# Two modulated transformer layers with attention, convolution, pooling and gated branches

A Trainium2 kernel in Tile, and a series of changes to it. Each change is traced through the code, then its result is given.

Apart from `make_identity`, the kernel does not issue its instructions as it traces them: the `_Rec` wrappers record each operation with an estimated cost into a `Plan`, over Python loops for two layers. `order` builds dependencies from overlapping tile regions, models the slots of every SBUF and PSUM tag, and list-schedules the five queues by key and by earliest start. `replay` then emits the operations sorted by planned start, with manual dependencies that hold each engine's order and the order of first writes per tag, while Tile adds the semaphores. Most matmuls use float32r high and low parts and accumulate in PSUM tiles of the tags "mm" and "s"; most transposes go through the small `pst` tiles. Weights stream through "wr" and "w" tiles, and the wide intermediates live in tags such as "pd", "h", "g" and "x".

## The inputs

The reference program's inputs, by name, type and shape:

~~~text
x: float32 [1, 512, 1024]
c: float32 [1, 1024]
ctx: float32 [1, 256, 1024]
c_ctx: float32 [1024]
w_mod: float32 [2, 1024, 6144]
b_mod: float32 [2, 6144]
g_norm1: float32 [2, 1024]
g_norm2: float32 [2, 1024]
w_in: float32 [2, 1024, 8352]
gq_a: float32 [2, 64]
gk_a: float32 [2, 64]
lam_a: float32 [2, 4, 64]
g_sub_a: float32 [2, 128]
g_cq: float32 [2, 384]
w_uq: float32 [2, 384, 768]
g_ckv: float32 [2, 256]
w_ukv: float32 [2, 256, 1024]
gq_b: float32 [2, 96]
gk_b: float32 [2, 96]
w_pool: float32 [2, 4, 128, 128]
s_pool: float32 [2, 512]
w_conv: float32 [2, 3, 512]
w_branch: float32 [2, 4, 512, 1024]
w_o: float32 [2, 1024, 1024]
w_ff1: float32 [2, 1024, 4096]
w_ff2: float32 [2, 4096, 1024]
~~~

## The kernel

This version passes the check below. Parts that the changes do not touch are left out, as marked.

~~~python
import math
from contextlib import ExitStack
import concourse.bass as bass
import concourse.tile as tile
from concourse import mybir
from concourse.masks import make_identity
from concourse._compat import with_exitstack
F32 = mybir.dt.float32
F32R = mybir.dt.float32r
I32 = mybir.dt.int32
AF = mybir.ActivationFunctionType
ALU = mybir.AluOpType
AX = mybir.AxisListType
DEPTH = 2
CT = 256
T = 768
EPS = 1e-6
C_BM, C_G1, C_G2, C_SP, C_WC, C_GCQ, C_GCKV, C_GS, NCOL = 0, 48, 56, 64, 68, 80, 83, 85, 86
R_GQA, R_GKA, R_GQB, R_GKB, R_LAM, NROW = 0, 64, 128, 224, 320, 576
LEAD = ({'A': (0.0, 0.95)},) * 2
NG = (32, 32)
FS = ((1, 1, 4, 4, 4, 4, 4, 4, 4, 4, 4, 4, 4, 4, 4),) * 2
class _Rec:
    def __init__(self, plan, eng, real):
        self.plan, self.eng, self.real = plan, eng, real
    def __getattr__(self, meth):
        def f(*a, **k):
            self.plan.rec(self.eng, getattr(self.real, meth), meth, a, k)
        return f
class Plan:
    ENG = ('PE', 'ACT', 'DVE', 'POOL', 'SP')
    def __init__(self):
        self.ops = []
        self.keys = []
        self.phase_ops = {}
        self.base = 0.0
        self.stream = 'B'
    def rec(self, eng, fn, meth, a, k):
        i = len(self.ops)
        ap0 = k['out'] if 'out' in k else a[0]
        outs = [ap0] + ([k['accum_out']] if k.get('accum_out') is not None else [])
        ins = [x for x in a[(0 if 'out' in k else 1):] if isinstance(x, bass.AP)]
        ins += [v for n, v in k.items() if n not in ('out', 'accum_out') and isinstance(v, bass.AP)]
        cost = self.cost(eng, meth, outs[0], ins, k)
        self.ops.append([eng, fn, a, k, cost, outs, ins])
        self.keys.append(0.0)
        self.phase_ops.setdefault(self.stream, []).append(i)
    def flush(self, span=None, lead=None):
        tot = {s: sum(self.ops[i][4] for i in o if self.ops[i][0] == 'PE') for s, o in self.phase_ops.items()}
        all_ = sum(tot.values())
        for s, o in self.phase_ops.items():
            t = 0.0
            f = all_ / max(tot[s], 1.0)
            off, sc = (lead or {}).get(s, (0.0, 1.0))
            for i in o:
                self.keys[i] = self.base + off * all_ + sc * t * f
                if self.ops[i][0] == 'PE':
                    t += self.ops[i][4]
        self.base += all_
        self.phase_ops = {}
        self.stream = 'B'
    @staticmethod
    def free(ap):
        n = 1
        for _, c in ap.ap[1:]:
            n *= c
        return n
    def cost(self, eng, meth, out, ins, k):
        n = self.free(out)
        if eng == 'PE':
            if meth == 'transpose':
                return 109.0 if n > 64 else 60.0
            if ins[0].dtype == F32R:
                return n / 2.4 + 3 if n >= 256 else 4 * n / 2.4
            return max(853.0, 4 * n / 2.4)
        if eng == 'ACT':
            psum = any(x.space == bass.MemoryType.PSUM for x in ins[:1])
            c = 0.833 * n + (52 if psum else 94)
            c += 93.0 * (len(ins) - 1) + (93.0 if k.get('accum_out') is not None else 0)
            return c
        if eng == 'DVE':
            psum = any(x.space == bass.MemoryType.PSUM for x in ins) or out.space == bass.MemoryType.PSUM
            if meth == 'tensor_reduce':
                return 1.04 * self.free(ins[0]) + 69
            if meth == 'reciprocal':
                return 6.4 * n + 69
            if meth == 'tensor_tensor':
                return 1.04 * n + 69
            if meth == 'scalar_tensor_tensor':
                return 1.04 * n + 69 + 60 * (len(ins) - 2)
            return (1.04 if psum else 0.52) * n + 69 + 60 * (len(ins) - 1)
        if eng == 'POOL':
            return 1.0 * n + 80
        return 500.0
    @staticmethod
    def region(ap):
        t = ap.tensor
        dims = list(ap.ap)
        if ap.space == bass.MemoryType.DRAM:
            hi = ap.offset + sum((c - 1) * s for s, c in dims) + 1
            return 0, 1, ap.offset, hi
        pitch = 1
        for d in t.shape[1:]:
            pitch *= d
        p0, f0 = divmod(ap.offset, pitch)
        f1 = f0 + sum((c - 1) * s for s, c in dims[1:]) + 1
        if ap.space == bass.MemoryType.PSUM:
            f0, f1 = f0 // 512 * 512, (f1 + 511) // 512 * 512
        return p0, p0 + dims[0][1], f0, f1
    def order(self):
        import heapq
        ops, n = self.ops, len(self.ops)
        preds = [set() for _ in range(n)]
        acc = {}
        tiles = {}
        for i, (eng, fn, a, k, cost, outs, ins) in enumerate(ops):
            touched = set()
            for w, aps in ((0, ins), (1, outs)):
                for ap in aps:
                    t = ap.tensor
                    if not hasattr(t, 'tag'):
                        continue
                    nm_ = t.name
                    r = self.region(ap)
                    ws, rs = acc.setdefault(nm_, ([], []))
                    for (q0, q1, g0, g1, j) in ws:
                        if q0 < r[1] and r[0] < q1 and g0 < r[3] and r[2] < g1 and j != i:
                            preds[i].add(j)
                    if w:
                        for (q0, q1, g0, g1, j) in rs:
                            if q0 < r[1] and r[0] < q1 and g0 < r[3] and r[2] < g1 and j != i:
                                preds[i].add(j)
                    if nm_ not in touched:
                        touched.add(nm_)
                        if nm_ not in tiles:
                            dram = ap.space == bass.MemoryType.DRAM
                            tiles[nm_] = [None if dram else t.tag, t.tag_meta.bufs if not dram else 0, i, 0]
                        tiles[nm_][3] += 1
                        if tiles[nm_][2] != i:
                            preds[i].add(tiles[nm_][2])
            for ap in ins:
                if hasattr(ap.tensor, 'tag'):
                    acc[ap.tensor.name][1].append((*self.region(ap), i))
            for ap in outs:
                if hasattr(ap.tensor, 'tag'):
                    ws, rs = acc[ap.tensor.name]
                    r = self.region(ap)
                    if eng == 'PE':
                        ws[:] = [x for x in ws if not (x[:4] == r)]
                    ws.append((*r, i))
        succ = [[] for _ in range(n)]
        for i in range(n):
            for j in preds[i]:
                succ[j].append(i)
        npred = [len(p) for p in preds]
        tagq, tagfree, first = {}, {}, {}
        optiles = [[] for _ in range(n)]
        for nm_, (tag, bufs, f, c) in tiles.items():
            if tag is None:
                continue
            if tag not in tagq:
                tagq[tag] = []
                tagfree[tag] = [0.0] * bufs
            tagq[tag].append((f, nm_))
            first.setdefault(f, []).append(nm_)
        self.alloc = {i: [tiles[x][0] for x in v] for i, v in first.items()}
        for tag in tagq:
            tagq[tag].sort()
            tagq[tag].reverse()
        for i, (eng, fn, a, k, cost, outs, ins) in enumerate(ops):
            s = set(ap.tensor.name for ap in outs + ins if hasattr(ap.tensor, 'tag'))
            optiles[i] = [x for x in s if tiles[x][0] is not None]
        left = {nm_: v[3] for nm_, v in tiles.items()}
        lastuse = {}
        ready_t = [0.0] * n
        E = {e: j for j, e in enumerate(self.ENG)}
        fut = [[] for _ in self.ENG]
        rdy = [[] for _ in self.ENG]
        tf = [0.0] * len(self.ENG)
        dma_free = 0.0
        res = []
        def try_slots(i):
            while first.get(i):
                nm_ = first[i][-1]
                tag = tiles[nm_][0]
                q = tagq[tag]
                if q[-1][1] != nm_ or not tagfree[tag]:
                    return False
                t = heapq.heappop(tagfree[tag])
                ready_t[i] = max(ready_t[i], t)
                q.pop()
                first[i].pop()
                if q and tagfree[tag]:
                    wake.append(q[-1][0])
            return True
        wake = []
        depok = [False] * n
        def enqueue(i):
            depok[i] = True
            if try_slots(i):
                heapq.heappush(fut[E[ops[i][0]]], (ready_t[i], i))
        def drain():
            while wake:
                j = wake.pop()
                if depok[j] and first.get(j):
                    if try_slots(j):
                        heapq.heappush(fut[E[ops[j][0]]], (ready_t[j], j))
        for i in range(n):
            if npred[i] == 0:
                enqueue(i)
        drain()
        done = 0
        while done < n:
            best, be = None, -1
            for e in range(len(self.ENG)):
                if rdy[e]:
                    c = tf[e]
                elif fut[e]:
                    c = max(tf[e], fut[e][0][0])
                else:
                    continue
                if best is None or c < best:
                    best, be = c, e
            if be < 0:
                stuck = [(t, q[-1]) for t, q in tagq.items() if q and not tagfree[t]]
                raise RuntimeError(f'planner stuck at {done}/{n}: {stuck[:8]}')
            while fut[be] and fut[be][0][0] <= best:
                _, i = heapq.heappop(fut[be])
                heapq.heappush(rdy[be], (self.keys[i], i))
            _, i = heapq.heappop(rdy[be])
            eng, cost = ops[i][0], ops[i][4]
            start = best
            tf[be] = start + cost
            fin = start + cost
            if eng == 'SP':
                b = 4 * self.free(ops[i][5][0]) * ops[i][5][0].ap[0][1]
                dma_free = max(dma_free, fin + 650) + b / 360.0
                fin = dma_free + 900
            res.append((start, i))
            done += 1
            for j in succ[i]:
                je = ops[j][0]
                if je == eng:
                    lat = {'PE': 0.0, 'SP': 0.0, 'DVE': 127.0}.get(eng, 143.0)
                else:
                    lat = 0.0 if eng == 'SP' else (362.0 if je == 'PE' else 200.0 if je == 'ACT' or eng == 'PE' else 152.0)
                if fin + lat > ready_t[j]:
                    ready_t[j] = fin + lat
                npred[j] -= 1
                if npred[j] == 0:
                    enqueue(j)
            for nm_ in optiles[i]:
                lastuse[nm_] = max(lastuse.get(nm_, 0.0), fin)
                left[nm_] -= 1
                if left[nm_] == 0:
                    tag = tiles[nm_][0]
                    heapq.heappush(tagfree[tag], lastuse[nm_] + 150.0)
                    if tagq[tag]:
                        wake.append(tagq[tag][-1][0])
            drain()
        self.model_time = max(tf)
        return res
    def replay(self, tc):
        res = sorted(self.order())
        prev = {}
        self.names = {}
        info = mybir.DependencyInfo(mybir.DependencyClass.NoSync, mybir.DependencyReason.DATA)
        for _, i in res:
            eng, fn, a, k = self.ops[i][:4]
            ins = fn(*a, **k).ins
            self.names[i] = ins.name
            if eng in prev:
                tc.add_manual_dep(ins, prev[eng][1], info, reason="engine order")
            prev[eng] = (eng, ins.name)
            for tag in self.alloc.get(i, ()):
                if tag in prev and prev[tag][0] != eng:
                    tc.add_manual_dep(ins, prev[tag][1], info, reason="slot order")
                prev[tag] = (eng, ins.name)
@with_exitstack
def tile_block(ctx, tc, xT, ccol, wmod, cols, rows, wqkv, wcq, wckv, wuq, wukv, wpool,
               wdense, wbr, wo, wff1, wff2, rope_a, rope_b, edges, out):
    nc = tc.nc
    plan = Plan()
    V, S, PE = _Rec(plan, 'DVE', nc.vector), _Rec(plan, 'ACT', nc.scalar), _Rec(plan, 'PE', nc.tensor)
    G, SP = _Rec(plan, 'POOL', nc.gpsimd), _Rec(plan, 'SP', nc.sync)
    def pool(name, bufs=1, **kw):
        return ctx.enter_context(tc.tile_pool(name=name, bufs=bufs, **kw))
    cpool = pool("const")
    hpool = pool("h", 16)
    gpool = pool("g", 24)
    xpool = pool("x", 8)
    wrp = pool("wr", 2)
    wpl = pool("w", 6)
    epool = pool("e", 3)
    tpool = pool("tmp", 4)
    pdp = pool("pd", 3)
    stp = pool("st", 12)
    nwp = pool("nw", 2)
    dpool = pool("d", 1, space=bass.MemoryType.DRAM)
    pmm = pool("pmm", 2, space=bass.MemoryType.PSUM)
    psp = pool("psp", 1, space=bass.MemoryType.PSUM)
    ptp = pool("ptp", 1, space=bass.MemoryType.PSUM)
    uid = [0]
    def nm(s):
        uid[0] += 1
        return f"{s}_{uid[0]}"
    def g_tile(shape=(128, T), n="g"):
        return gpool.tile(list(shape), F32R, tag="g", name=nm(n))
    def tmp(shape=(128, 800), n="tmp"):
        return tpool.tile(list(shape), F32, tag="tmp", name=nm(n))
    def xt_tile(dt=F32, shape=(128, T), n="xx"):
        return xpool.tile(list(shape), dt, tag="x", name=nm(n))
    def st(n=16):
        return stp.tile([128, n], F32, tag="st" + plan.stream, name=nm("st"))
    def mm():
        return pmm.tile([128, 1024], F32, tag="mm", name=nm("mm"))
    def pst(cols_):
        return ptp.tile([128, cols_], F32, tag="pt" + plan.stream, name=nm("pst"))
    def wload(src, n, in_g=False):
        raw = wrp.tile([128, n], F32, tag="wr", name=nm("wr"))
        SP.dma_start(raw, src)
        if in_g:
            hi = g_tile((128, n), "wgh")
            lo = g_tile((128, n), "wgl")
        else:
            hi = wpl.tile([128, n], F32R, tag="w", name=nm("wh"))
            lo = wpl.tile([128, n], F32R, tag="w", name=nm("wl"))
        S.activation(hi, raw, AF.Copy)
        V.tensor_tensor(out=lo, in0=raw, in1=hi, op=ALU.subtract)
        return hi, lo
    def split_to(hi, lo, src):
        S.activation(hi, src, AF.Copy)
        V.tensor_tensor(out=lo, in0=src, in1=hi, op=ALU.subtract)
    def rsqrt(ss, n, scale):
        nw = nwp.tile([128, 4, 16], F32, tag="nw" + plan.stream, name=nm("nw"))
        v, y, t, h = (nw[:, i, :n] for i in range(4))
        for a, b, s_ in ([(0, n, scale)] if isinstance(scale, float) else scale):
            V.tensor_scalar(nw[:, 0, a:b], ss[:, a:b], s_, EPS, op0=ALU.mult, op1=ALU.add)
        V.tensor_scalar(y.bitcast(I32), v.bitcast(I32), -0.5, 1597463007.0, op0=ALU.mult, op1=ALU.add)
        for _ in range(3):
            V.tensor_tensor(out=t, in0=y, in1=y, op=ALU.mult)
            V.scalar_tensor_tensor(out=h, in0=t, scalar=-0.5, in1=v, op0=ALU.mult, op1=ALU.mult)
            V.scalar_tensor_tensor(out=y, in0=h, scalar=1.5, in1=y, op0=ALU.add, op1=ALU.mult)
        return y
    ident = cpool.tile([128, 128], F32, name="ident")
    make_identity(nc, ident)
    ones = cpool.tile([128, 128], F32, name="ones")
    G.memset(ones, 1.0)
    ctile = cpool.tile([128, DEPTH, NCOL], F32, name="ctile")
    SP.dma_start(ctile, cols)
    TA = cpool.tile([128, 4, 6, 64], F32, name="TA")
    TB = cpool.tile([128, 4, 6, 32], F32, name="TB")
    gno = cpool.tile([128, 64], F32, name="gno")
    neglam = cpool.tile([128, 1], F32, name="neglam")
    krope = cpool.tile([128, 6, 32], F32, name="krope")
    edge = cpool.tile([128, 4, 2, 8], F32, name="edge")
    SP.dma_start(edge, edges)
    mods = [cpool.tile([128, 48, 2], F32, name=f"mod{l}") for l in range(DEPTH)]
    def col(l, c, n=1):
        return ctile[:, l, c:c + n]
    silu = cpool.tile([128, 8, 2], F32, name="silu")
    def make_silu():
        SP.dma_start(silu, ccol)
        th = st(16)
        thv = th.rearrange("p (a b) -> p a b", b=2)
        S.activation(thv, silu, AF.Tanh, scale=0.5)
        V.tensor_scalar(thv, thv, 0.5, 0.5, op0=ALU.mult, op1=ALU.add)
        V.tensor_tensor(out=silu, in0=silu, in1=thv, op=ALU.mult)
    def mod_bias(l, ch, nv):
        m = mods[l][:, 8 * ch:8 * ch + 8, 0:nv]
        V.tensor_tensor(out=m, in0=m, in1=col(l, C_BM + 8 * ch, 8).unsqueeze(2).to_broadcast([128, 8, nv]), op=ALU.add)
    def mod_chunk_pe(l, ch):
        ps = mm()
        for kt in range(8):
            raw = wpl.tile([128, 1024], F32, tag="w", name=nm("wm"))
            SP.dma_start(raw, wmod[l, kt * 128:(kt + 1) * 128, ch * 1024:(ch + 1) * 1024])
            for h in range(2):
                PE.matmul(ps[0:2, h * 512:(h + 1) * 512], lhsT=silu[:, kt, :], rhs=raw[:, h * 512:(h + 1) * 512],
                          start=(kt == 0), stop=(kt == 7))
        row = wrp.tile([128, 1024], F32, tag="wr", name=nm("mrow"))
        S.activation(row[0:2, :], ps[0:2, :], AF.Copy)
        pt = pst(16)
        for j in range(8):
            PE.transpose(pt[:, 2 * j:2 * j + 2], row[0:2, j * 128:(j + 1) * 128], ident[0:2, 0:2])
        V.tensor_tensor(out=mods[l][:, 8 * ch:8 * ch + 8, :], in0=pt.rearrange("p (a b) -> p a b", b=2),
                        in1=col(l, C_BM + 8 * ch, 8).unsqueeze(2).to_broadcast([128, 8, 2]), op=ALU.add)
    def mod_chunk(l, ch):
        nv = 2 if l < DEPTH - 1 or ch < 2 else 1
        acc = [wpl.tile([128, 1024], F32, tag="w", name=nm("macc")) for _ in range(nv)]
        for kt in range(8):
            raw = wrp.tile([128, 1024], F32, tag="wr", name=nm("wm"))
            SP.dma_start(raw, wmod[l, kt * 128:(kt + 1) * 128, ch * 1024:(ch + 1) * 1024])
            for v in range(nv):
                if kt == 0:
# ... lines 395 to 400 left out
        for v in range(nv):
            for h in range(2):
                pt = pst(512)
                for j in range(4):
                    PE.transpose(pt[:, j * 128:(j + 1) * 128], acc[v][:, (4 * h + j) * 128:(4 * h + j + 1) * 128], ident)
                V.tensor_reduce(mods[l][:, 8 * ch + 4 * h:8 * ch + 4 * h + 4, v],
                                pt.rearrange("p (a b) -> p a b", b=128), axis=AX.X, op=ALU.add)
# ... lines 408 to 410 left out
    def mod_step(n=1):
        for _ in range(n):
            while modq:
                if next(modq[0], 0) == 0:
                    modq.pop(0)
                    continue
                break
    def segs(full):
        return ([(0, CT, 1)] if full else []) + [(CT, T, 0)]
    def dense(ps, wh, wl, col0, acts, full):
        n = len(acts)
        for kt in range(n):
            ah, al = acts[kt]
            for i, (w, a) in enumerate(((wh, ah), (wh, al), (wl, ah))):
                for c0, c1, _ in segs(full):
                    PE.matmul(ps[:, CT + c0:CT + c1], lhsT=w[:, kt, col0:col0 + 128], rhs=a[:, c0:c1],
                              start=(kt == 0 and i == 0), stop=(kt == n - 1 and i == 2))
    def acc_square(x_t, ss, first, full):
        c0 = 0 if full else CT
        if first:
            S.activation(ss[:, c0:], x_t[:, c0:T], AF.Square)
        else:
            sq = tmp()
            S.activation(sq[:, c0:T], x_t[:, c0:T], AF.Square)
            V.tensor_tensor(out=ss[:, c0:], in0=ss[:, c0:], in1=sq[:, c0:T], op=ALU.add)
    def modnorm(l, x_t, ss, c_g, m0, full):
# ... lines 437 to 443 left out
        pss = psp.tile([128, 1024], F32, tag="s", name=nm("pss"))
        for j in range(t0, 6):
            PE.transpose(pss[:, j * 128:(j + 1) * 128], ss[:, j * 128:(j + 1) * 128], ident)
        sst = st()
        V.tensor_reduce(sst[:, t0:6], pss[:, t0 * 128:T].rearrange("p (a b) -> p a b", b=128), axis=AX.X, op=ALU.add)
# ... lines 449 to 453 left out
        R = mm()
        for c0, c1, _ in segs(full):
            PE.matmul(R[:, CT + c0:CT + c1], lhsT=ones, rhs=dg[:, c0 // 128:c1 // 128, :].rearrange("p a b -> p (a b)"),
                      start=True, stop=True)
        res = []
        for d in range(8):
            hi = hpool.tile([128, T], F32R, tag="h", name=nm("hh"))
            lo = hpool.tile([128, T], F32R, tag="h", name=nm("hl"))
# ... lines 462 to 465 left out
            for c0, c1, v in segs(full):
                sh = mods[l][:, 8 * m0 + d, v:v + 1]
                S.activation(hi[:, c0:c1], t[:, c0:c1], AF.Identity, bias=sh)
                V.scalar_tensor_tensor(out=lo[:, c0:c1], in0=t[:, c0:c1], scalar=sh, in1=hi[:, c0:c1].bitcast(F32),
                                       op0=ALU.add, op1=ALU.subtract)
            res.append((hi, lo))
        return res
    def tables(l):
        rw = tmp((128, NROW), "rw")
        SP.dma_start(rw, rows[l:l + 1, :].partition_broadcast(128))
        ra = tmp((128, 2, 6, 64), "ra")
        SP.dma_start(ra, rope_a)
        rb = tmp((128, 2, 6, 32), "rb")
        SP.dma_start(rb, rope_b)
        V.tensor_scalar(rw[:, R_GQA:R_GQA + 64], rw[:, R_GQA:R_GQA + 64], 0.125, None, op0=ALU.mult)
        V.tensor_scalar(rw[:, R_GQB:R_GQB + 96], rw[:, R_GQB:R_GQB + 96], float(96 ** -0.5), None, op0=ALU.mult)
        for i, r0 in enumerate((R_GQA, R_GKA)):
            def bc(o, n):
                return rw[:, r0 + o:r0 + o + n].unsqueeze(1).to_broadcast([128, 6, n])
# ... lines 485 to 488 left out
            def bc(o, n):
                return rw[:, r0 + o:r0 + o + n].unsqueeze(1).to_broadcast([128, 6, n])
# ... lines 491 to 502 left out
    def tokmm(ps, off, n, h, w, tt, passes_w):
        nk = len(h)
        sl = slice(tt * 128, tt * 128 + 128)
        for kt in range(nk):
            hh, hl = h[kt]
            wh, wl = w(kt)
            for i, (a, b) in enumerate(((hh, wh), (hh, wl), (hl, wh))):
                PE.matmul(ps[:, off:off + n], lhsT=a[:, sl], rhs=b, start=(kt == 0 and i == 0),
                          stop=(kt == nk - 1 and i == 2))
    def chunk_w(l, c):
        us = []
        for k in range(2):
            hi, lo = wload(wqkv[l, c, k], 1024)
            us.append((hi.rearrange("p (k c) -> p k c", c=256), lo.rearrange("p (k c) -> p k c", c=256)))
        return lambda kt: (us[kt // 4][0][:, kt % 4, :], us[kt // 4][1][:, kt % 4, :])
    def halves(x_only):
        return [(2, 3), (4, 5)] if x_only else [(0, 1, 2), (3, 4, 5)]
    def a_qk(l, h1, hp, isk):
        w = chunk_w(l, (2 if isk else 0) + hp)
        res = [(g_tile(n="qkh"), g_tile(n="qkl")) for _ in range(2)]
        GC, GS = TA[:, 2 * isk], TA[:, 2 * isk + 1]
        for tl in halves(l == DEPTH - 1 and not isk):
            n = len(tl)
            ps = mm()
            for j, tt in enumerate(tl):
                tokmm(ps, j * 256, 256, h1, w, tt, None)
            N = n * 256
# ... lines 530 to 541 left out
            def v4(x, a=0, b=64):
                return x[:, :N].rearrange("p (n g f) -> p n g f", g=4, f=64)[:, :, :, a:b]
            def tb(x, a=0, b=64):
                return x[:, t0:t0 + n, a:b].unsqueeze(2).to_broadcast([128, n, 4, b - a])
# ... lines 546 to 549 left out
            for hd in range(2):
                pt = pst(n * 128)
                for j in range(n):
                    PE.transpose(pt[:, j * 128:(j + 1) * 128], o[:, j * 256 + hd * 128:j * 256 + hd * 128 + 128], ident)
                split_to(res[hd][0][:, t0 * 128:(t0 + n) * 128], res[hd][1][:, t0 * 128:(t0 + n) * 128], pt)
        return res
    def a_v(l, h1, hp):
        w = chunk_w(l, 4 + hp)
        res = [[None, None], [None, None]]
        for hf, tl in enumerate(halves(False)):
            ps = mm()
            for j, tt in enumerate(tl):
                tokmm(ps, j * 256, 256, h1, w, tt, None)
            for hd in range(2):
                v = g_tile((128, 3, 2, 128), "va")
                src = ps[:, :768].rearrange("p (n c) -> p n c", c=256)[:, :, hd * 128:(hd + 1) * 128]
                split_to(v[:, :, 0, :], v[:, :, 1, :], src)
                res[hd][hf] = v
        return res
    def scores(qh, ql, kh, kl, pr, t, nk):
        ps = psp.tile([128, 1024], F32, tag="s", name=nm("sc"))
        for i, (a, b) in enumerate(((qh, kh), (qh, kl), (ql, kh))):
            for c0, c1 in ((0, min(nk, 512)), (512, nk)):
                if c1 > c0:
                    PE.matmul(ps[:, c0:c1], lhsT=a[pr, t * 128:t * 128 + 128], rhs=b[pr, c0:c1],
                              start=(i == 0), stop=(i == 2))
        return ps
    def softmax_exp(ps, nk, s_, i):
        V.tensor_reduce(s_[:, i:i + 1], ps[:, :nk], axis=AX.X, op=ALU.max, negate=True)
        e = epool.tile([128, T], F32, tag="e", name=nm("e"))
        S.activation(e[:, :nk], ps[:, :nk], AF.Exp, bias=s_[:, i:i + 1], accum_out=s_[:, i + 2:i + 3])
        return e
    def a_attn(l, q, k, v, head, ydr):
# ... lines 583 to 586 left out
        for t in range(t0, 6):
# ... lines 588 to 601 left out
            for b0 in range(0, nt, 3):
                bn = min(3, nt - b0)
                pt = pst(bn * 128)
                for b in range(bn):
                    PE.transpose(pt[:, b * 128:(b + 1) * 128], es[0][:, (b0 + b) * 128:(b0 + b + 1) * 128], ident)
                pv = pt.rearrange("p (a b) -> p a b", b=128)
                split_to(ph[:, b0:b0 + bn, :], pl[:, b0:b0 + bn, :], pv)
            po = pst(256)
            for kt in range(nt):
                rhs = v[kt // 3][:, kt % 3].rearrange("p a b -> p (a b)")
                PE.matmul(po, lhsT=ph[:, kt, :], rhs=rhs, start=(kt == 0), stop=False)
                PE.matmul(po, lhsT=pl[:, kt, :], rhs=rhs, start=False, stop=(kt == nt - 1))
            S.activation(ob[:, t, :], po[:, 128:256], AF.Copy)
            V.tensor_tensor(out=ob[:, t, :], in0=po[:, 0:128], in1=ob[:, t, :], op=ALU.add)
# ... lines 616 to 624 left out
        for b0 in range(t0, 6, 3 if t0 == 0 else 2):
            bn = 3 if t0 == 0 else 2
            pt = pst(bn * 128)
            for b in range(bn):
                PE.transpose(pt[:, b * 128:(b + 1) * 128], ob[:, b0 + b, :], ident)
            V.tensor_scalar(yt[:, b0 * 128:(b0 + bn) * 128], pt, col(l, C_GS), 1.0 - li, op0=ALU.mult, op1=ALU.mult)
        SP.dma_start(ydr[0][head][:, t0 * 128:T], yt[:, t0 * 128:T])
    def rope_b_apply(dst, u, n, g, tab, t0, rbuf):
        GC, GS = TB[:, 2 * tab], TB[:, 2 * tab + 1]
        def tb(x, a, b):
            return x[:, t0:t0 + n, a:b].unsqueeze(2).to_broadcast([128, n, g, b - a])
        V.tensor_tensor(out=rbuf[:, :, :, 0:16], in0=u[:, :, :, 16:32], in1=tb(GS, 0, 16), op=ALU.mult)
        V.tensor_tensor(out=rbuf[:, :, :, 16:32], in0=u[:, :, :, 0:16], in1=tb(GS, 16, 32), op=ALU.mult)
        V.tensor_tensor(out=u, in0=u, in1=tb(GC, 0, 32), op=ALU.mult)
        V.tensor_tensor(out=dst, in0=u, in1=rbuf, op=ALU.add)
    def b_latent(l, h1):
# ... lines 641 to 647 left out
        for p in range(1 if last else 0, 3):
            ps = mm()
            for j in range(2):
                tokmm(ps, j * 512, 384, h1, lambda kt: uq[kt], 2 * p + j, None)
# ... lines 652 to 659 left out
            for f in range(3):
                pt = pst(256)
                for j in range(2):
                    PE.transpose(pt[:, j * 128:(j + 1) * 128], sc[:, j, f * 128:(f + 1) * 128], ident)
                c0 = p * 256
                S.activation(cq[f][0][:, c0:c0 + 256], pt, AF.Copy, scale=col(l, C_GCQ + f))
# ... lines 666 to 673 left out
        for p in range(3):
            ps = mm()
            for j in range(2):
                tokmm(ps, j * 512, 288, h1, lambda kt: us[kt], 2 * p + j, None)
# ... lines 678 to 689 left out
            for f in range(2):
                pt = pst(256)
                for j in range(2):
                    PE.transpose(pt[:, j * 128:(j + 1) * 128], sc[:, j, f * 128:(f + 1) * 128], ident)
                c0 = p * 256
                S.activation(ckv[f][0][:, c0:c0 + 256], pt, AF.Copy, scale=col(l, C_GCKV + f))
# ... lines 696 to 698 left out
    def b_q(l, cq, g):
        last = l == DEPTH - 1
        w = []
        for k0, kn in ((0, 2), (2, 1)):
            hi, lo = wload(wuq[l, g, :, k0 * 384:(k0 + kn) * 384], kn * 384)
            for k in range(kn):
                w.append((hi[:, k * 384:(k + 1) * 384], lo[:, k * 384:(k + 1) * 384]))
        res = [(g_tile(n="bqh"), g_tile(n="bql")) for _ in range(4)]
        for p in range(1 if last else 0, 3):
            ps = mm()
            for j in range(2):
                tokmm(ps, j * 512, 384, cq, lambda kt: w[kt], 2 * p + j, None)
# ... lines 711 to 720 left out
            def rb(a, n):
                return r[:, a:a + 8].rearrange("p (n h) -> p n h", h=4).unsqueeze(3).to_broadcast([128, 2, 4, n])
# ... lines 723 to 726 left out
            for h2 in range(2):
                pt = pst(512)
                for hh in range(2):
                    for j in range(2):
                        PE.transpose(pt[:96, hh * 256 + j * 128:hh * 256 + (j + 1) * 128], qn[:, j, 2 * h2 + hh, :], ident)
                for hh in range(2):
                    q_ = res[2 * h2 + hh]
                    split_to(q_[0][:96, p * 256:(p + 1) * 256], q_[1][:96, p * 256:(p + 1) * 256],
                             pt[:96, hh * 256:(hh + 1) * 256])
        return res
    def b_kv(l, ckv, hp):
        hi, lo = wload(wukv[l, hp // 2, :, (hp % 2) * 512:(hp % 2 + 1) * 512], 512)
        def w(kt):
            return hi[:, kt * 256:(kt + 1) * 256], lo[:, kt * 256:(kt + 1) * 256]
        res = [(g_tile(n="bkh"), g_tile(n="bkl")) for _ in range(2)]
        vt = [g_tile((128, 6, 2, 64), "bv") for _ in range(2)]
        for hf, tl in enumerate(halves(False)):
            ps = mm()
            for j, tt in enumerate(tl):
                tokmm(ps, j * 256, 256, ckv, w, tt, None)
# ... lines 747 to 761 left out
            for hd in range(2):
                pt = pst(384)
                for j in range(3):
                    PE.transpose(pt[:96, j * 128:(j + 1) * 128], kn[:, 2 * j + hd, :], ident)
# ... lines 766 to 798 left out
    def dunit(l, ct):
        hi, lo = wload(wdense[l, ct], 1024)
        return hi.rearrange("p (k c) -> p k c", c=128), lo.rearrange("p (k c) -> p k c", c=128)
    def pad_segs(full, a, b):
        return ([(0, CT, a)] if full else []) + [(CT, T, b)]
    def pool_branch(l, h1, g, ydr):
# ... lines 805 to 808 left out
        s_ = pdp.tile([128, 800], F32, tag="pd", name=nm("pool"))
# ... lines 810 to 836 left out
        dh = wpl.tile([128, T], F32R, tag="w", name=nm("dh"))
        dl = wpl.tile([128, T], F32R, tag="w", name=nm("dl"))
# ... lines 839 to 849 left out
    def conv_branch(l, h1, i, ydr):
# ... lines 851 to 860 left out
        u = pdp.tile([128, 800], F32, tag="pd", name=nm("cu"))
# ... lines 862 to 869 left out
        def wc(k):
            return col(l, C_WC + 4 * k + i)
# ... lines 872 to 880 left out
    def gate_unit(l, h1, n, d, gdr):
        full = l < DEPTH - 1
        c0 = 0 if full else CT
        wh, wl = dunit(l, 16 + 8 * n + d)
        ps = mm()
        dense(ps, wh, wl, 0, h1, full)
        gt = pdp.tile([128, T], F32, tag="pd", name=nm("gt"))
        S.activation(gt[:, c0:], ps[:, CT + c0:1024], AF.Tanh, scale=0.5)
        if gdr is None:
            return gt
        SP.dma_start(gdr[n][d][:, c0:], gt[:, c0:])
# ... lines 892 to 894 left out
    ss = pdp.tile([128, T], F32, tag="pd", name="ss0")
# ... lines 896 to 903 left out
    for l in range(DEPTH):
        full = l < DEPTH - 1
        c0 = 0 if full else CT
        ydr = [[dpool.tile([2, 128, T] if n == 1 else [128, T], F32, tag=f"y{l}{n}{k}", name=f"y{l}{n}{k}") for k in range(4)]
               for n in range(4)]
        gdr = [[dpool.tile([128, T], F32, tag=f"g{l}{n}{k}", name=f"g{l}{n}{k}") for k in range(8)] for n in range(4)]
        h1 = modnorm(l, x_cur, ss, C_G1, 0, True)
        if l > 0:
            x_src = []
            for d in range(8):
                dt_ = dpool.tile([128, T], F32, tag=f"xs{l}{d}", name=f"xs{l}{d}")
# ... lines 915 to 924 left out
        def do_fill(i):
            while fill and (nfill - len(fill)) < nfill * sum(slots[:i + 1]) / sum(slots):
                fill.pop(0)()
                mod_step()
# ... lines 929 to 959 left out
        for ni, n in enumerate(order):
# ... lines 961 to 974 left out
            for dp in range(4):
# ... lines 976 to 978 left out
                for dd in range(2):
                    d = 2 * dp + dd
                    if (n, d) in early:
                        gt = pdp.tile([128, T], F32, tag="pd", name=nm("gt"))
# ... lines 983 to 1005 left out
        ss = pdp.tile([128, T], F32, tag="pd", name=nm("ss"))
# ... lines 1007 to 1019 left out
        def ff1(f):
            hi, lo = wload(wff1[l, f], 1024)
            ps = mm()
            dense(ps, hi.rearrange("p (k c) -> p k c", c=128), lo.rearrange("p (k c) -> p k c", c=128), 0, h2, full)
            a = tmp()
            S.activation(a[:, c0:T], ps[:, CT + c0:1024], AF.Relu)
            S.activation(a[:, c0:T], a[:, c0:T], AF.Square)
            ah = g_tile(n="ah")
            al = g_tile(n="al")
            split_to(ah[:, c0:], al[:, c0:], a[:, c0:T])
            acts[f] = (ah, al)
            mod_step()
        ss = None if not full else pdp.tile([128, T], F32, tag="pd", name=nm("ss"))
# ... lines 1033 to 1062 left out
def _prep(i):
    import numpy as np
    def A(k):
        return np.asarray(i[k], dtype=np.float32)
    def c(a):
        return np.ascontiguousarray(a)
# ... lines 1069 to 1073 left out
    def colify(a):
        return a.reshape(DEPTH, -1, 128).transpose(2, 0, 1)
# ... lines 1076 to 1084 left out
    def unit(a, n):
        return c(a.reshape(DEPTH, 8, 128, n, 128).transpose(0, 3, 2, 1, 4)).reshape(DEPTH, n, 128, 1024)
# ... lines 1087 to 1091 left out
    def rope(rot):
        n = rot // 4
        row = np.repeat(np.arange(8, dtype=np.float32), 64)
        cl = np.tile(np.arange(64, dtype=np.float32), 8)
        inv = (np.float32(10000.0) ** (-np.arange(n, dtype=np.float32) / n)).astype(np.float32)
        ang = np.concatenate([row[:, None] * inv, cl[:, None] * inv], axis=-1).astype(np.float32)
        cs, sn = np.cos(ang.astype(np.float64)), np.sin(ang.astype(np.float64))
        cos = np.concatenate([np.ones((CT, rot)), np.concatenate([cs, cs], 1)], 0)
        sin = np.concatenate([np.zeros((CT, rot)), np.concatenate([-sn, sn], 1)], 0)
        return c(np.stack([cos, sin]).astype(np.float32).reshape(2, 6, 128, rot).transpose(2, 0, 1, 3))
# ... lines 1102 to 1110 left out
_ORDER = ['xT', 'ccol', 'wmod', 'cols', 'rows', 'wqkv', 'wcq', 'wckv', 'wuq', 'wukv', 'wpool', 'wdense', 'wbr', 'wo',
          'wff1', 'wff2', 'rope_a', 'rope_b', 'edges']
def build(nc, shapes):
    import concourse.tile as _tile
    args = [nc.dram_tensor(f"in_{k}_dram", list(shapes[k]), F32, kind="ExternalInput").ap() for k in _ORDER]
    o = nc.dram_tensor("out_0_dram", [8, 128, 512], F32, kind="ExternalOutput").ap()
    with _tile.TileContext(nc, schedule_with_timeline_sim=True) as tc:
        tile_block(tc, *args, o)
def kernel(**inputs):
    import numpy as _np
    import concourse.bacc as _bacc
    from concourse.bass_utils import run_bass_kernel_spmd as _run
    d = _prep(inputs)
    nc = _bacc.Bacc("TRN2", target_bir_lowering=False, num_devices=1, dynamic_dma_scratch_size=1024)
    build(nc, {k: v.shape for k, v in d.items()})
    r = _run(nc, [{f"in_{k}_dram": d[k] for k in _ORDER}], core_ids=[0])
    y = r.results[0]["out_0_dram"]
    return _np.ascontiguousarray(_np.asarray(y).reshape(1024, 512).T).reshape(1, 512, 1024)
~~~

## The check

Each version is built for the chip and then run in the instruction-level simulator with its race detector on. The run must end, and the outputs must be finite and agree with the reference within bounds. A version can fail by a data race (a PSUM bank conflict among them), a semaphore race, a deadlock, NaN or inf, wrong values, a read of memory that it has not written, or a refusal by the build. The simulator fills memory that was never written with NaN and refuses most reads of bytes that still belong to an earlier tile. Tile gives a tile its slot at its first write; tiles of one tag take their slots in the order in which the code first writes them, while other ready work may be reordered; a deadlock over slots is found when the kernel is built.

## Change 1, to the kernel above

~~~diff
--- before.py
+++ after.py
@@ -241,9 +241,9 @@
             for j in succ[i]:
                 je = ops[j][0]
                 if je == eng:
-                    lat = {'PE': 0.0, 'SP': 0.0, 'DVE': 127.0}.get(eng, 143.0)
+                    lat = {'PE': 0.0, 'SP': 0.0}.get(eng, 60.0)
                 else:
-                    lat = 0.0 if eng == 'SP' else (362.0 if je == 'PE' else 200.0 if je == 'ACT' or eng == 'PE' else 152.0)
+                    lat = 0.0 if eng == 'SP' else (360.0 if je == 'PE' else 180.0)
                 if fin + lat > ready_t[j]:
                     ready_t[j] = fin + lat
                 npred[j] -= 1
@@ -263,12 +263,10 @@
     def replay(self, tc):
         res = sorted(self.order())
         prev = {}
-        self.names = {}
         info = mybir.DependencyInfo(mybir.DependencyClass.NoSync, mybir.DependencyReason.DATA)
         for _, i in res:
             eng, fn, a, k = self.ops[i][:4]
             ins = fn(*a, **k).ins
-            self.names[i] = ins.name
             if eng in prev:
                 tc.add_manual_dep(ins, prev[eng][1], info, reason="engine order")
             prev[eng] = (eng, ins.name)
@@ -299,7 +297,7 @@
     dpool = pool("d", 1, space=bass.MemoryType.DRAM)
     pmm = pool("pmm", 2, space=bass.MemoryType.PSUM)
     psp = pool("psp", 1, space=bass.MemoryType.PSUM)
-    ptp = pool("ptp", 1, space=bass.MemoryType.PSUM)
+    ptp = pool("ptp", 2, space=bass.MemoryType.PSUM)
     uid = [0]
     def nm(s):
         uid[0] += 1
@@ -315,7 +313,9 @@
     def mm():
         return pmm.tile([128, 1024], F32, tag="mm", name=nm("mm"))
     def pst(cols_):
-        return ptp.tile([128, cols_], F32, tag="pt" + plan.stream, name=nm("pst"))
+        if plan.stream == 'B':
+            return mm()[:, 0:cols_]
+        return ptp.tile([128, cols_], F32, tag="pt", name=nm("pst"))
     def wload(src, n, in_g=False):
         raw = wrp.tile([128, n], F32, tag="wr", name=nm("wr"))
         SP.dma_start(raw, src)
~~~

The change gives stream B's `pst` tiles slices of `mm` tiles, puts all other `pst` tiles under one two-buffer tag "pt", alters the planner's latency constants, and drops `self.names`. Two things are to be checked: whether the two "mm" slots suffice for stream B's transposes while other `mm` tiles are live, and whether everything that used `pst` or `self.names` works with what remains.

`mm()` draws from `pmm`, two slots of 1024 fp32, and `order` grants a tag's slots in recorded order through `tagq`. In the printed users, such as `b_q`, at most one `ps` is live, and each `pt` is filled and read before the next `pst` call. `mod_chunk_pe` copies `ps` into `row` before its `pt` is written. That is one `ps` and one `pt`, two tiles for two slots, so the oldest unfinished operation finds a slot. `replay` keeps its engine and slot chains, and every wait points backward in the planned list.

`mm()[:, 0:cols_]` starts on a bank, and the largest printed request, `pst(512)`, is 2 KiB, one bank. Slices take `rearrange`, as `ps[:, :768]` does in `a_v`. "pt" needs 2 banks beside 4 for "mm" and 2 for "s", eight in all. The new latencies are not negative, so a successor still starts after its predecessor. `self.names` is printed only on the two removed lines; the chains use `ins.name`.

Verdict: it passes the check.

Result: the version passed the check.

## Change 2, on top of change 1

~~~diff
--- before.py
+++ after.py
@@ -163,7 +163,6 @@
                 tagfree[tag] = [0.0] * bufs
             tagq[tag].append((f, nm_))
             first.setdefault(f, []).append(nm_)
-        self.alloc = {i: [tiles[x][0] for x in v] for i, v in first.items()}
         for tag in tagq:
             tagq[tag].sort()
             tagq[tag].reverse()
@@ -262,18 +261,10 @@
         return res
     def replay(self, tc):
         res = sorted(self.order())
-        prev = {}
-        info = mybir.DependencyInfo(mybir.DependencyClass.NoSync, mybir.DependencyReason.DATA)
-        for _, i in res:
-            eng, fn, a, k = self.ops[i][:4]
-            ins = fn(*a, **k).ins
-            if eng in prev:
-                tc.add_manual_dep(ins, prev[eng][1], info, reason="engine order")
-            prev[eng] = (eng, ins.name)
-            for tag in self.alloc.get(i, ()):
-                if tag in prev and prev[tag][0] != eng:
-                    tc.add_manual_dep(ins, prev[tag][1], info, reason="slot order")
-                prev[tag] = (eng, ins.name)
+        with tc.manual_schedule():
+            for _, i in res:
+                eng, fn, a, k = self.ops[i][:4]
+                fn(*a, **k)
 @with_exitstack
 def tile_block(ctx, tc, xT, ccol, wmod, cols, rows, wqkv, wcq, wckv, wuq, wukv, wpool,
                wdense, wbr, wo, wff1, wff2, rope_a, rope_b, edges, out):
~~~

The change removes `self.alloc` and the manual engine-order and slot-order dependencies from `replay`, and issues the planned operations inside `tc.manual_schedule()` instead. Two things are to be checked: whether `tc.manual_schedule()` keeps the issued order on each engine while Tile still adds all semaphores, and whether each tile's first write in the order of `res` follows the last use of the tile whose slot it takes.

Tile records RAW, WAR and WAW for each instruction as it is emitted and derives the semaphores from the ordered instructions. The removed edges were of class `NoSync` and carried order only. Inside `tc.manual_schedule()`, `fn(*a, **k)` is called in the order of `sorted(self.order())`. Even if Tile moved other ready work, the first writes of a tag would keep this order, as the check states. The only printed reader of `self.alloc` was the removed loop.

In `order`, an operation is enqueued when `npred` reaches 0, and its start is not below the `fin` of any predecessor, so it stands in `res` after all it depends on. The edge `preds[i].add(tiles[nm_][2])` makes the claiming operation the first one on its tile. A slot returns to `tagfree` only at `left[nm_] == 0`, with the time `lastuse[nm_] + 150.0`, and `try_slots` raises `ready_t[i]` to that time. A first write therefore stands after every use of the tile it replaces. Data waits and slot waits all point backward in one list, so its earliest unissued operation always has its inputs and a slot, and no circle can form.

Verdict: it passes the check.

Result: the version passed the check.

## Change 3, on top of change 2

~~~diff
--- before.py
+++ after.py
@@ -240,9 +240,9 @@
             for j in succ[i]:
                 je = ops[j][0]
                 if je == eng:
-                    lat = {'PE': 0.0, 'SP': 0.0}.get(eng, 60.0)
+                    lat = {'PE': 0.0, 'SP': 0.0, 'DVE': 127.0}.get(eng, 143.0)
                 else:
-                    lat = 0.0 if eng == 'SP' else (360.0 if je == 'PE' else 180.0)
+                    lat = 0.0 if eng == 'SP' else (362.0 if je == 'PE' else 200.0 if je == 'ACT' or eng == 'PE' else 152.0)
                 if fin + lat > ready_t[j]:
                     ready_t[j] = fin + lat
                 npred[j] -= 1
@@ -288,7 +288,7 @@
     dpool = pool("d", 1, space=bass.MemoryType.DRAM)
     pmm = pool("pmm", 2, space=bass.MemoryType.PSUM)
     psp = pool("psp", 1, space=bass.MemoryType.PSUM)
-    ptp = pool("ptp", 2, space=bass.MemoryType.PSUM)
+    ptp = pool("ptp", 1, space=bass.MemoryType.PSUM)
     uid = [0]
     def nm(s):
         uid[0] += 1
~~~

The change cuts `ptp` from two buffers to one and restores the earlier latency constants, leaving stream B's `pst` on `mm` and `replay` under `tc.manual_schedule()`. Two things are to be checked: whether every "pt" tile is fully read in the issued order before the next is first written, and whether the order planned with these latencies never needs a third live "mm" tile.

Only streams other than 'B' reach `ptp.tile`, all under the tag "pt", now one slot. The printed users read a `pt` out before they ask for the next: `a_qk` ends each `hd` pass with `split_to`, and `a_attn` splits each `pt` before `po` is first written and copies `po` to `ob` before the next `t`. One live tile fits one slot. In `order` the successor's claim takes its time from `lastuse[nm_] + 150.0`, so in the emitted list the last read precedes the next first write.

In the recorded order of the printed users, stream B holds at most a `ps` and one `mm()[:, 0:cols_]` slice: `b_latent` and `b_q` each read a `pt` before the next is made. Two live tiles meet the two slots of `pmm`. Grants follow recorded order in `tagq`, so the oldest unfinished operation is never refused, whatever the latencies; these are not negative and only move starts. The edge to `tiles[nm_][2]` keeps every use behind its claim. PSUM use is 4 banks for "mm", 2 for "s" and 1 for "pt", seven of eight.

Verdict: it passes the check.

Result: the version passed the check.
